# A change to a kernel

A Trainium2 kernel in raw Bass. Each change is traced through the code before it is run; then its result is given, and at the end why.

## The inputs

From the reference program:

~~~python
D_MODEL = 1024
BATCH = 1
SEQ = 1024
DEPTH = 2
PLE_DIM = 256
N_HEADS_DIFF = 4
DIFF_HEAD_DIM = 128
DIFF_HALF = DIFF_HEAD_DIM // 2
N_HEADS_FOX = 4
FOX_HEAD_DIM = 128
DIFF_W = N_HEADS_DIFF * DIFF_HEAD_DIM
FOX_W = N_HEADS_FOX * FOX_HEAD_DIM
MIX_W_EVEN = DIFF_W + FOX_W
EVEN_IN = 3 * DIFF_W + 3 * FOX_W + N_HEADS_FOX
Q_BLOCK = 128
GLA_HEADS = 4
GLA_DK = (D_MODEL // 2) // GLA_HEADS
GLA_DV = D_MODEL // GLA_HEADS
GLA_LOWRANK = 16
GLA_GATE_NORM = 16.0
GLA_CHUNK = 64
MIX_W_ODD = GLA_HEADS * GLA_DV
ODD_IN = 2 * GLA_HEADS * GLA_DK + 2 * GLA_HEADS * GLA_DV + GLA_LOWRANK
D_FF = 4 * D_MODEL
EPS = 1e-6
N_EVEN = (DEPTH + 1) // 2
N_ODD = DEPTH // 2
kernel_name = "hybrid_diff_fox_gla_trunk"
_drawn_inputs = setup_inputs
def setup_inputs(seed: int = 0) -> dict:
    key = jax.random.key(seed)
    ks = jax.random.split(key, 32)
    def nrm(k, shape, scale):
        return jax.random.normal(k, shape, jnp.float32) * scale
    def gain(k, shape):
        return 1.0 + 0.02 * jax.random.normal(k, shape, jnp.float32)
    return {
        "x": nrm(ks[0], (BATCH, SEQ, D_MODEL), 1.0),
        "p": nrm(ks[1], (DEPTH, BATCH, SEQ, PLE_DIM), 1.0),
        "norm_mix": gain(ks[2], (DEPTH, D_MODEL)),
        "norm_mlp": gain(ks[3], (DEPTH, D_MODEL)),
        "norm_ple": gain(ks[4], (DEPTH, D_MODEL)),
        "norm_final": gain(ks[5], (D_MODEL,)),
        "even_w_in": nrm(ks[6], (N_EVEN, D_MODEL, EVEN_IN), D_MODEL ** -0.5),
        "even_b_f": jax.random.uniform(ks[7], (N_EVEN, N_HEADS_FOX), jnp.float32, 1.0, 4.0),
        "lam_q1": nrm(ks[8], (N_EVEN, DIFF_HALF), 0.1),
        "lam_k1": nrm(ks[9], (N_EVEN, DIFF_HALF), 0.1),
        "lam_q2": nrm(ks[10], (N_EVEN, DIFF_HALF), 0.1),
        "lam_k2": nrm(ks[11], (N_EVEN, DIFF_HALF), 0.1),
        "diff_subln": gain(ks[12], (N_EVEN, DIFF_HEAD_DIM)),
        "even_w_o": nrm(ks[13], (N_EVEN, MIX_W_EVEN, D_MODEL), MIX_W_EVEN ** -0.5),
        "odd_w_in": nrm(ks[14], (N_ODD, D_MODEL, ODD_IN), D_MODEL ** -0.5),
        "odd_w_gk": nrm(ks[15], (N_ODD, GLA_LOWRANK, GLA_HEADS * GLA_DK), GLA_LOWRANK ** -0.5),
        "odd_b_gk": nrm(ks[16], (N_ODD, GLA_HEADS * GLA_DK), 0.1),
        "gla_onorm": gain(ks[17], (N_ODD, GLA_DV)),
        "odd_w_o": nrm(ks[18], (N_ODD, MIX_W_ODD, D_MODEL), MIX_W_ODD ** -0.5),
        "w_up": nrm(ks[19], (DEPTH, D_MODEL, D_FF), D_MODEL ** -0.5),
        "w_down": nrm(ks[20], (DEPTH, D_FF, D_MODEL), D_FF ** -0.5),
        "w_ple_gate": nrm(ks[21], (DEPTH, D_MODEL, D_MODEL), D_MODEL ** -0.5),
        "w_ple_proj": nrm(ks[22], (DEPTH, PLE_DIM, D_MODEL), PLE_DIM ** -0.5),
    }
def setup_inputs(seed=0):
    import zlib
    import numpy as np
    out = dict(_drawn_inputs(seed))
    spreads = {}
    factors = {'norm_ple': 49.634,
     'norm_final': 7.282,
     'lam_k1': 8.0,
     'lam_q2': 8.0,
     'diff_subln': 5.114,
     'odd_b_gk': 3.101,
     'gla_onorm': 30.901,
     'norm_mlp': 2.786}
    for name, (base, spread) in spreads.items():
        noise = np.random.default_rng([zlib.crc32(name.encode()), seed]).standard_normal(out[name].shape)
        drawn = base * np.exp(spread * noise) if base else spread * noise
        out[name] = __import__('jax').numpy.asarray(drawn.astype(out[name].dtype))
    for name, factor in factors.items():
        out[name] = (out[name] * factor).astype(out[name].dtype)
    return out
~~~

## The kernel

This version passes the check below. Parts that the changes do not touch are left out, as marked.

~~~python
from contextlib import ExitStack
import concourse.bass as bass
from concourse import mybir
from concourse.alu_op_type import AluOpType as ALU
F32 = mybir.dt.float32
F32R = mybir.dt.float32r
I32 = mybir.dt.int32
ACT = mybir.ActivationFunctionType
AX = mybir.AxisListType.X
ds = bass.ds
P = 128
D = 1024
SEQ = 1024
KT = D // P
HALF = SEQ // 2
# ... lines 16 to 27 left out
DIFF_HEADS = 4
GLA_HEADS = 4
# ... lines 30 to 35 left out
SIG_GATE1 = SIG_MIX1 + 4 * GLA_HEADS
LAM_INIT = 0.8 - 0.6 * 1.0
MASKED = -1.0e30
LOW_ROW = 32
GATE_ROWS = LOW_ROW + DIFF_HEADS
SUB_LAG = DIFF_HEADS
O_ORDER = [0, 1, 2, 4, 5, 6, 3, 7]
# ... lines 43 to 49 stand in the diff
    def __init__(self, counts, units):
        left = KT * units - sum(counts)
        assert left >= 0, left
        self.counts = list(counts[:-1]) + [counts[-1] + left]
        self.units = units
    def complete(self, point):
        return sum(self.counts[:point]) // KT
# ... lines 57 to 66 left out
class Idx:
    def __init__(self, c, terms=()):
        self.c, self.terms = c, tuple(terms)
    def __add__(self, n):
        if isinstance(n, Idx):
            return Idx(self.c + n.c, self.terms + n.terms)
        return Idx(self.c + n, self.terms)
    def times(self, m):
        return Idx(self.c * m, [(k * m, r) for k, r in self.terms])
    def half(self):
        return Idx(self.c // 2, [(k // 2, r) for k, r in self.terms])
    @property
    def parity(self):
        assert all(k % 2 == 0 for k, _ in self.terms)
        return self.c % 2
    def at(self, add=0):
        v = self.c + add
        for k, r in self.terms:
            v = r * k + v
        return v
    def cols(self, n, scale=None, add=0):
        s = self.times(n if scale is None else scale)
        return ds(s.at(add), n)
class Chain:
    def __init__(self, eng, sem):
        self.eng, self.sem, self.base, self.n = eng, sem, Idx(0), 0
    def link(self, ins):
        self.n += 1
        ins.then_inc(self.sem, 1)
        self.eng.wait_ge(self.sem, self.base.at(self.n))
    def enter(self, reg, steps, start=0):
# ... lines 98 to 115 left out
PLAN = [plan_layer(0), plan_layer(1)]
# ... lines 117 to 168 left out
def build_trunk(nc, x_t, p_t, panels, folds, gains, b_f, lam_vec, g_sub, w_gk, b_gk, g_on, out_t):
# ... lines 170 to 173 left out
    with ctx:
# ... lines 175 to 183 left out
        def sb(name, shape, dt=F32):
            return ctx.enter_context(nc.sbuf_tensor(name, shape, dt))
        def sem(name):
            return ctx.enter_context(nc.semaphore(name))
# ... lines 188 to 192 left out
        a_hi, a_lo, p_raw, pp = m["a_hi"], m["a_lo"], m["p_raw"], m["pp"]
# ... lines 194 to 209 left out
        b_hi, b_lo, o_raw, pt_hi, pt_lo = m["b_hi"], m["b_lo"], m["o_raw"], m["pt_hi"], m["pt_lo"]
# ... lines 211 to 224 left out
        wraw = sb("wraw", [P, 2, KT, P])
        whi = sb("whi", [P, 2, KT, P], F32R)
        wlo = sb("wlo", [P, 2, KT, P], F32R)
        rstd = sb("rstd", [P, SEQ])
        m = overlay([("sumsq", [P, 2, HALF], F32)],
                    [("q2_rest", [P, SEQ], F32R)])
        sumsq, q2_rest = m["sumsq"], m["q2_rest"]
        m = overlay([("zt", [P, 2, HALF], F32), ("zs", [P, 2, HALF], F32)],
                    [("cm", [P, SEQ], F32R), ("q1_rest", [P, SEQ], F32R)])
        zt, zs, cm, q1_rest = m["zt"], m["zs"], m["cm"], m["q1_rest"]
        ones = sb("ones", [P, P])
# ... lines 236 to 241 left out
        gcol = sb("gcol", [P, 7 * KT])
# ... lines 243 to 253 left out
        SEL = 36
        EB = 40
        EPSC = 60
        MARK = 50
        gemm_ps = ctx.enter_context(nc.psum_tensor("gemm_ps", [P, 2, HALF], F32))
        s_ps = ctx.enter_context(nc.psum_tensor("s_ps", [P, 2, SEQ], F32))
# ... lines 260 to 268 left out
        w_loaded = [sem("w_loaded0"), sem("w_loaded1")]
        w_hi_ready, w_lo_ready = sem("w_hi_ready"), sem("w_lo_ready")
        unit_ready, unit_free = sem("unit_ready"), sem("unit_free")
        x_hi_ready, x_lo_ready = sem("x_hi_ready"), sem("x_lo_ready")
        sq_ready, sq_added = sem("sq_ready"), sem("sq_added")
        norm_sum, norm_ms, norm_root = sem("norm_sum"), sem("norm_ms"), sem("norm_root")
# ... lines 275 to 293 left out
        h_spilled, p_loaded, out_stored = sem("h_spilled"), sem("p_loaded"), sem("out_stored")
        p_hi_ready, p_lo_ready = sem("p_hi_ready"), sem("p_lo_ready")
        sig_ready, h_ready, o_gated = sem("sig_ready"), sem("h_ready"), sem("o_gated")
        final_ready, final_gp = sem("final_ready"), sem("final_gp")
# ... lines 298 to 358 left out
        def late_part(name, kk):
# ... lines 360 to 364 left out
            if name == "T4" and kk < 2:
                return zt[:, kk]
            return hid_raw[:, {("T2", 3): 0, ("T3", 3): 1, ("T4", 2): 2, ("T4", 3): 0}[name, kk]]
        def piece(o, half):
            return h[:, o, half_cols(half)]
        def taken_at(layer, s, j):
            return BLOCKS * SUBS * layer + TAKEN.index((s, j)) + 1
        def t_made(layer, s, name):
# ... lines 373 to 378 stand in the diff
        def _(sp):
            def load_panel(p):
                if not (isinstance(p.at(), int) and p.at() < 2):
                    sp.wait_ge(w_lo_ready, p.at(-1))
                sp.dma_start(wraw[:, p.parity].rearrange("p k m -> p (k m)"),
                             panels[p.cols(1)].rearrange("a p n -> p (a n)")).then_inc(w_loaded[p.parity], 16)
            def load_panels(first, count):
# ... lines 386 to 388 left out
                with sp.Fori(0, count // 2) as i:
                    for s in range(2):
                        load_panel(Idx(first + s, [(2, i)]))
            for layer, st in enumerate(PLAN):
                if layer == 0:
                    sp.dma_start(h[:, 0, half_cols(1)], x_t[0, :, half_cols(1)]).then_inc(x_loaded[0], 16)
                    load_panel(Idx(0))
                    load_panel(Idx(1))
                    for o in range(2, KT, 2):
                        sp.dma_start(h[:, o], x_t[o]).then_inc(x_loaded[o], 16)
# ... lines 399 to 401 left out
                def wo_and_residual(o, first):
                    if first and layer == 1:
                        sp.wait_ge(gla_o, GLA_HEADS * NQT)
                        sp.wait_ge(h_spilled, 16 * KT)
# ... lines 406 to 408 left out
                    if first and layer == 0:
                        sp.wait_ge(scores_ready, task(Idx(HEADS - 1), NQT - 1, 0, False).at(1))
                    if not (first and layer == 1):
                        residual(o, first)
                def residual(o, first):
                    src = x_t if layer == 0 else h_dram
                    for s in range(2):
                        if not (first and layer == 0):
                            sp.wait_ge(h_loaded[s], (o.half() + 4 * layer).times(16).at())
# ... lines 418 to 420 left out
                if layer == 0:
                    sp.wait_ge(o_evacuated, 4 * HEADS + 1)
                with sp.Fori(1, KT // 2) as i:
                    wo_and_residual(Idx(0, [(2, i)]), False)
                def load_raw(n):
# ... lines 426 to 432 left out
                    first, size = fold_offset(layer, n), P * pieces_of(n)
# ... lines 434 to 437 left out
                def store(n, i, src, count, stored):
                    sp.wait_ge(hid_ready, 4 * (UPS * layer + n) + count)
                    sp.dma_start(hid_dram[n, i], src).then_inc(stored, 16)
                def load_hidden(s, name):
                    if s == 0:
                        sp.wait_ge(up_lo_ready, len(UP_LO) * (layer + 1))
                        sp.wait_ge(up_t3_ready, 4 * (layer + 1))
                    elif name == "B11":
                        sp.wait_ge(hid_lo_ready, taken_at(layer, s - 1, X_BLOCK.index("T2")))
                        sp.wait_ge(t_ready, t_made(layer, s - 1, "T4"))
                    else:
                        last = {"B12": "T3", "B22": "B22", "B21": "T4"}[name]
                        sp.wait_ge(hid_lo_ready, taken_at(layer, s - 1, X_BLOCK.index(last)))
# ... lines 451 to 453 left out
                    sp.wait_ge(stored, 16 * (number + 1))
                    sp.dma_start(hid_raw[:, B_RAW[name]], hid_dram[s, B_RAW[name]]).then_inc(raw_loaded[name], 16)
# ... lines 456 to 472 left out
                for n in range(UPS, TURNS):
                    s = n - UPS + 2
                    if n + 2 < TURNS:
                        load_raw(n + 2)
                    if s < SUBS:
                        for name in ("B11", "B12", "B22", "B21"):
# ... lines 479 to 493 stand in the diff
                nc.tensor.matmul(out, hi_w, hi_x, start=start, stop=False, skip_group_check=True)
                nc.tensor.matmul(out, hi_w, lo_x, start=False, stop=False, skip_group_check=True)
                return nc.tensor.matmul(out, lo_w, hi_x, start=False, stop=stop, skip_group_check=True)
            def norm_sums(n, out=s_ps[:, 0]):
                for half in range(2):
                    pe.wait_ge(sq_added, 16 * n + 15 + half)
                    nc.tensor.matmul(out[:, half_cols(half)], ones[:], sumsq[:, half], start=True,
                                     stop=True).then_inc(norm_sum, 1)
            def unit(p, half, hi, lo, x_base=None, k_order=range(KT), places=range(KT), half_major=False):
                s, u = p.parity, p.times(2) + half
                if 0 in places:
                    if half == 0:
                        pe.wait_ge(w_lo_ready, p.at(1))
                    if not (isinstance(u.at(), int) and u.at() < 2):
                        pe.wait_ge(unit_free, u.at(-1))
# ... lines 509 to 514 left out
                if KT - 1 in places:
                    last.then_inc(unit_ready, 1)
# ... lines 517 to 529 left out
            def stage(p, count, hi, lo, x_base=None, norm=None, k_order=range(KT), begun=0, half_major=False):
                if x_base is not None:
                    for s in range(2):
                        first = s == 0
                        panel(p + s, hi, lo, x_base if first else None, norm if first else None,
                              k_order if first else range(KT), begun if first else 0, half_major)
                    p, count = p + 2, count - 2
                with pe.Fori(0, count // 2) as i:
                    for s in range(2):
                        panel(p + Idx(s, [(2, i)]), hi, lo)
            def attention(hd, diff, share):
# ... lines 541 to 548 left out
                def scores(i, mp):
# ... lines 550 to 552 left out
                    for c0 in range(0, keys, HALF):
# ... lines 554 to 557 left out
                        if diff:
                            k_both = k_pair[mp][:, c0:c1]
                            nc.tensor.matmul(out, q_twice[mp][:, qs], k_both, start=True, stop=False,
                                             skip_group_check=True)
                            nc.tensor.matmul(out, q_rest[mp][:, qs], k_both, start=False, stop=False,
                                             skip_group_check=True)
# ... lines 564 to 702 left out
            def rest_of_layer(layer):
# ... lines 704 to 717 left out
                def fold_turn(n):
                    t, count = turn_of(layer, n), pieces_of(n)
                    down = n >= UPS
                    for j, (_, _, name, start) in enumerate(FOLD):
                        out = BANKS[n % 2][name]
                        pe.wait_ge(blk_lo_ready, BLOCKS * t + j + 1)
                        if j == 0 and n == 1:
                            pe.wait_ge(unit_free, 2 * st["gate"])
                            pe.wait_ge(norm_ms, 2 * (st["norm"] + 1) + 2)
# ... lines 727 to 751 left out
                for j in range(4):
                    p = st["ple"] + j
                    s = p % 2
                    pe.wait_ge(w_lo_ready, p + 1)
# ... lines 756 to 760 left out
                    for e in range(2):
                        if j:
                            pe.wait_ge(unit_free, 2 * p + e - 1)
                        for b in range(2):
                            for k in range(2):
                                o = k * HALF + (2 * e + b) * P
                                last = product(s_ps[:, 1 - e, half_cols(b)], wh[:, o:o + P], wl[:, o:o + P],
                                               a_hi[:, 4 + k, half_cols(half)], a_hi[:, 6 + k, half_cols(half)],
# ... lines 769 to 775 stand in the diff
                if k == KT - 1:
                    norm_sums(st["norm"])
                for p in range(2):
                    if k == 0:
                        pe.wait_ge(w_lo_ready, p + 1)
                    for half in range(2):
                        pe.wait_ge(x_lo_ready, 2 * k + half + 1)
                        out = gemm_ps[:, half] if p == 0 else to_ps[:, half_cols(half)]
                        last = product(out, whi[:, p, k], wlo[:, p, k], a_hi[:, k, half_cols(half)],
                                       a_lo[:, k, half_cols(half)], k == 0, k == KT - 1)
                        if k == KT - 1:
                            last.then_inc(unit_ready, 1)
            pe.wait_ge(ph_ready, 1)
            for n, out in enumerate((s_ps[:, 1], gemm_ps[:].rearrange("p h n -> p (h n)"))):
                p = st["heads"] + 1 + n
                pe.wait_ge(w_lo_ready, p + 1)
                if n:
                    pe.wait_ge(unit_free, 2)
                for half in range(2):
                    for k in range(KT):
                        last = product(out[:, half_cols(half)], whi[:, p % 2, k], wlo[:, p % 2, k],
                                       a_hi[:, k, half_cols(half)], a_lo[:, k, half_cols(half)], k == 0, k == KT - 1)
                    last.then_inc(unit_ready, 1)
# ... lines 799 to 803 left out
            st = PLAN[1]
            panel(Idx(st["mix"]), a_hi, a_lo, Idx(st["x_mix"]), st["norm"])
            gk_sums(Idx(0))
            p = Idx(st["heads"])
            for j in range(4):
                panel(p + j, a_hi, a_lo)
            gla_head(Idx(0), GLA_SHARE[8], p + 4, p + 1, True)
            with pe.Fori(1, GLA_HEADS - 1) as i:
                hd = Idx(0, [(1, i)])
                gla_head(hd, GLA_SHARE[12], hd.times(6) + (st["heads"] + 2), hd.times(6) + (st["heads"] - 1), True)
# ... lines 814 to 820 stand in the diff
            gp.dma_start(gcol[:], gains).then_inc(gains_loaded, 16)
            gp.dma_start(colc[:, GSUB:GSUB + 1], g_sub).then_inc(const_loaded, 16)
            gp.dma_start(colc[0:GATE_ROWS, BF:BF + 1], b_f).then_inc(const_loaded, 16)
            gp.dma_start(colc[:, BGK:BGK + GLA_HEADS], b_gk).then_inc(const_loaded, 16)
            gp.dma_start(colc[:, GON:GON + 2], g_on).then_inc(const_loaded, 16)
            gp.dma_start(wgk_all[:], w_gk).then_inc(const_loaded, 16)
            gp.dma_start(lam_in, lam_vec.rearrange("a n -> (a n)").partition_broadcast(P)).then_inc(const_loaded, 16)
            steps.link(nc.gpsimd.memset(ident[:], 0.0))
            steps.link(nc.gpsimd.affine_select(out=ident[:], in_=ident[:], compare_op=ALU.not_equal, fill=1.0,
                                               base=0, pattern=[[-1, P]], channel_multiplier=1))
            steps.link(nc.gpsimd.memset(colc[:, SEL:SEL + DIFF_HEADS], 0.0))
            for row in (0, LOW_ROW):
                sel = colc[:, SEL:SEL + DIFF_HEADS]
                steps.link(nc.gpsimd.affine_select(out=sel, in_=sel, compare_op=ALU.not_equal, fill=1.0, base=-row,
                                                   pattern=[[-1, DIFF_HEADS]], channel_multiplier=1))
            steps.link(nc.gpsimd.memset(mask_f, 0.0))
            nc.gpsimd.affine_select(out=mask_f, in_=mask_f, compare_op=ALU.is_ge, fill=MASKED,
                                    base=0, pattern=[[-1, P]], channel_multiplier=1).then_inc(gp_const, 1)
            def add_squares(n, o, half):
                a = o.times(2) + (16 * n + half)
                gp.wait_ge(sq_ready, a.at(1))
                return a
            def tile_squares(n, o, first):
                for half in range(2):
                    a = add_squares(n, o, half)
                    if first:
                        if n >= 1:
                            gp.wait_ge(norm_sum, 2 * n)
                        nc.gpsimd.tensor_copy(sumsq[:, half], zs[:, half]).then_inc(sq_added, 1)
                    else:
                        gp.wait_ge(sq_added, a.at(-1))
                        nc.gpsimd.tensor_tensor(sumsq[:, half], sumsq[:, half], zs[:, half],
                                                ALU.add).then_inc(sq_added, 1)
            def all_squares(n, after=None):
                tile_squares(n, Idx(0), True)
                if after:
                    after(Idx(0))
                with gp.Fori(1, KT) as o:
                    tile_squares(n, Idx(0, [(1, o)]), False)
                    if after:
                        after(Idx(0, [(1, o)]))
# ... lines 862 to 876 left out
            for layer, st in enumerate(PLAN):
# ... lines 878 to 929 left out
                def t3_lo(kk):
                    gp.wait_ge(up_hi_ready, len(UP_ORDER) * layer + UP_ORDER.index((4, kk)) + 1)
                    hi, lo = up_block(4, kk)
                    nc.gpsimd.tensor_tensor(lo, late_part("T3", kk), hi, ALU.subtract).then_inc(up_t3_ready, 1)
# ... lines 934 to 953 left out
                for n in range(TURNS):
# ... lines 955 to 971 left out
                    if n == LAST - 1:
                        for o in range(2):
                            tile_squares(st["norm"] + 2, Idx(o), o == 0)
                for o in range(2, KT):
                    tile_squares(st["norm"] + 2, Idx(o), False)
                def spill(o):
# ... lines 978 to 991 stand in the diff
            A = nc.scalar.activation
            eps = colc[:, EPSC:EPSC + 1]
            def w_hi(p):
                if p.at() is not None and isinstance(p.at(), int) and p.at() >= PANELS:
                    return
                act.wait_ge(w_loaded[p.parity], p.half().times(16).at(16))
                if not (isinstance(p.at(), int) and p.at() < 2):
                    act.wait_ge(unit_ready, p.times(2).at(-2))
                A(whi[:, p.parity], wraw[:, p.parity], ACT.Copy).then_inc(w_hi_ready, 1)
            def finish(n, o, half, next_hi):
                a = o.times(2) + (16 * n + half)
                src = h[:, o.cols(1), half_cols(half)].rearrange("p a n -> p (a n)")
                if not (isinstance(a.at(), int) and a.at() < 2):
                    act.wait_ge(sq_added, a.at(-1))
                if next_hi is not None:
                    A(next_hi[:, o.cols(1), half_cols(half)].rearrange("p a n -> p (a n)"), src, ACT.Copy,
                      scale=gcol[:, o.cols(1, add=KT * n)]).then_inc(x_hi_ready, 1)
                A(zs[:, half], src, ACT.Square).then_inc(sq_ready, 1)
            def ln_exp_tables():
                nc.scalar.preload_act_table_set("natural_log_exp_and_others")
            def norm_root_of(n, src=s_ps[:, 0]):
                for half in range(2):
                    act.wait_ge(norm_sum, 2 * n + half + 1)
                    r = rstd[:, half_cols(half)]
                    A(r, src[:, half_cols(half)], ACT.Ln, scale=1.0 / D, bias=eps).then_inc(norm_ms, 1)
                    act.wait_ge(norm_ms, 2 * n + half + 1)
                    A(r, r, ACT.Exp, scale=-0.5).then_inc(norm_root, 1)
# ... lines 1019 to 1025 left out
            def split_k(hd, mp):
                act.wait_ge(unit_free, hd.times(6).at(6))
                own = map_rows(mp)
                A(k_pair[mp][own], k_raw[own], ACT.Copy)
            def split_q(mp):
                own = map_rows(mp)
                A(q_twice[mp][own], q_raw[own], ACT.Copy).then_inc(qk_hi_ready, 1)
            def second_q(mp):
                own, other = map_rows(mp), map_rows(1 - mp)
                A(q_twice[mp][other], q_raw[own], ACT.Copy).then_inc(q_second_ready, 1)
# ... lines 1036 to 1045 left out
            def split_gates(hd):
                A(cm[0:GATE_ROWS], c_row[0:GATE_ROWS], ACT.Copy,
                  scale=colc[0:GATE_ROWS, hd.cols(1, add=SEL - DIFF_HEADS)]).then_inc(cm_hi_ready, 1)
# ... lines 1049 to 1181 left out
            def rest_of_layer(layer):
# ... lines 1183 to 1256 left out
                def next_hi(o, half):
# ... lines 1258 to 1265 left out
                    A(b_hi[:, o, half_cols(half)], piece(o, half), ACT.Copy,
                      scale=g(st["norm"] + 2, o)).then_inc(x_hi_ready, 1)
# ... lines 1268 to 1298 left out
                for n in range(TURNS):
                    for j in range(BLOCKS):
# ... lines 1301 to 1324 left out
                        if n == LAST and j == 4:
                            act.wait_ge(fold_done, BLOCKS * turn_of(layer, LAST) + 3)
                            w_hi(Idx(st["gate"]))
# ... lines 1328 to 1331 left out
                w_hi(Idx(st["gate"] + 1))
                act.wait_ge(p_loaded, 16 * (layer + 1))
                A(a_hi[:, 4:6], p_raw[:], ACT.Copy).then_inc(p_hi_ready, 1)
                for o in range(KT):
                    for half in range(2):
                        tail_square(o, half)
                norm_root_of(st["norm"] + 2, to_ps)
                def sigmoid(p, o, half):
                    act.wait_ge(unit_free, p.times(2).at(half + 1))
                    act.wait_ge(sq_added, (o.times(2) + (16 * (st["norm"] + 3) + half)).at(-1))
                    A(zs[:, half], zt[:, half], ACT.Sigmoid).then_inc(sig_ready, 1)
# ... lines 1343 to 1354 stand in the diff
                for j in range(1, 5):
# ... lines 1356 to 1369 stand in the diff
            ln_exp_tables()
            w_hi(Idx(0))
            act.wait_ge(gains_loaded, 16)
            for o in range(KT):
                for half in range(2):
                    act.wait_ge(x_first if (o, half) == (0, 0) else x_loaded[o], 16)
                    finish(0, Idx(o), half, a_hi)
                if o == 0:
                    w_hi(Idx(1))
            act.wait_ge(gp_const, 1)
            A(ident_r[:], ident[:], ACT.Copy)
            A(mask_r[:], mask_f, ACT.Copy)
            act.wait_ge(const_ready, 1)
            A(negones_r[:], ones[:], ACT.Copy, scale=-1.0).then_inc(ph_ready, 1)
            w_hi(Idx(2))
            norm_root_of(0)
            act.wait_ge(const_ready, 2)
            A(colc[:, LAM1:LAM1 + 2], colc[:, LAM1:LAM1 + 2], ACT.Exp).then_inc(lam_exp, 1)
# ... lines 1388 to 1406 left out
            with act.Fori(1, GLA_HEADS - 1) as i:
# ... lines 1408 to 1413 left out
            act.wait_ge(unit_ready, 2 * st["wo"])
            for half in range(2):
                for o in range(KT):
                    if half == 0 and o == KT - 2:
                        output_gate(Idx(st["heads"] + 23), (1,))
                    if o == KT - 1:
                        act.wait_ge(o_gated, half + 1)
                    split_o(o_raw1, Idx(o), (half,))
# ... lines 1422 to 1427 stand in the diff
            V = nc.vector
            def w_lo(p):
                if isinstance(p.at(), int) and p.at() >= PANELS:
                    return
                dve.wait_ge(w_hi_ready, p.at(1))
                V.tensor_tensor(wlo[:, p.parity], wraw[:, p.parity], whi[:, p.parity],
                                ALU.subtract).then_inc(w_lo_ready, 1)
            def tile_of(t, o, half):
                return t[:, o.cols(1), half_cols(half)].rearrange("p a n -> p (a n)")
            def split_lo(n, o, half, x, hi, lo):
                dve.wait_ge(x_hi_ready, x.at(1))
                V.scalar_tensor_tensor(tile_of(lo, o, half), tile_of(h, o, half), gcol[:, o.cols(1, add=KT * n)],
                                       tile_of(hi, o, half), ALU.mult, ALU.subtract).then_inc(x_lo_ready, 1)
            def norm_scale(n):
                dve.wait_ge(norm_root, 2 * n + 2)
            def bank(half, rows=P):
                return gemm_ps[0:rows, half]
            def evacuate_raw(hd, u, src=None, weights=True):
# ... lines 1446 to 1448 left out
                dve.wait_ge(unit_ready, p.times(2).at(half + 1))
                dst = (q_raw, k_raw, v_t)[u // 2][:, half_cols(half)]
                if u < 2:
                    V.scalar_tensor_tensor(dst, src, colc[:, hd.cols(1, add=QS)],
                                           rstd[:, half_cols(half)], ALU.mult, ALU.mult).then_inc(unit_free, 1)
                else:
                    V.tensor_tensor(dst, src, rstd[:, half_cols(half)], ALU.mult).then_inc(unit_free, 1)
# ... lines 1456 to 1461 left out
            def q_rest_of(mp):
                own = map_rows(mp)
                V.tensor_tensor(q_rest[mp][own], q_raw[own], q_twice[mp][own],
                                ALU.subtract).then_inc(qk_lo_ready, 1)
# ... lines 1466 to 1617 left out
            def last_gates(p):
# ... lines 1619 to 1625 left out
                def gate(half):
                    dve.wait_ge(sig_ready, SIG_GATE1 - 2 + half + 1)
                    steps.link(V.tensor_tensor(zt[:, half], zt[:, half], zs[:, half], ALU.mult))
                    o = o_raw1[:, KT - 1, half_cols(half)]
                    V.scalar_tensor_tensor(o, o, colc[:, GON + 1:GON + 2], zt[:, half], ALU.mult,
                                           ALU.mult).then_inc(o_gated, 1)
                    dve.wait_ge(o_gated, half + 1)
# ... lines 1633 to 1644 left out
            def gla_head(hd, share, first, following):
# ... lines 1646 to 1701 left out
                V.tensor_tensor(dec[:].rearrange("p (c n) -> p c n", n=P),
                                b[:, :, P - 1:P].to_broadcast([P, NQT, P]), b, ALU.subtract).then_inc(dec_in, 1)
# ... lines 1704 to 1706 left out
                for c in range(NQT):
# ... lines 1708 to 1717 left out
                    V.tensor_copy(o_raw1[:, hd.times(2).cols(2, scale=1), c * P:(c + 1) * P],
                                  s_ps[:, c % 2, 0:DV].rearrange("p (t n) -> p t n", n=P)).then_inc(gla_o_free, 1)
# ... lines 1720 to 1729 left out
                steps.link(last)
                take(len(share.counts))
            def pairs(count, body, links=0):
                with dve.Fori(0, count // 2) as i:
                    steps.enter(i, links)
# ... lines 1735 to 1740 stand in the diff
                    return gcol[:, KT * n + o:KT * n + o + 1]
                def t_part(name, kk):
                    n, e, o = st["norm"] + 1, 2 * kk, 2 * kk + 1
                    done = 16 * layer
                    first, minus, col = {"T1": (piece(e, 1), G_PART, g(n, e)),
# ... lines 1746 to 1754 left out
                    V.scalar_tensor_tensor(late_part(name, kk), first, col, minus, ALU.mult,
                                           ALU.subtract).then_inc(up_t_ready, 1)
                def up_lo(j, kk):
                    name, (hi, lo) = X_BLOCK[j], up_block(j, kk)
                    dve.wait_ge(up_hi_ready, len(UP_ORDER) * layer + UP_ORDER.index((j, kk)) + 1)
                    if name in B_RAW:
                        o, half = 2 * kk + (name != "B11"), int(name == "B22")
                        V.scalar_tensor_tensor(lo, piece(o, half), g(st["norm"] + 1, o), hi, ALU.mult,
                                               ALU.subtract).then_inc(up_lo_ready, 1)
                    else:
                        V.tensor_tensor(lo, late_part(name, kk), hi, ALU.subtract).then_inc(up_lo_ready, 1)
                def w_blk_lo(n, j):
                    dve.wait_ge(blk_hi_ready, BLOCKS * turn_of(layer, n) + j + 1)
                    V.tensor_tensor(flat(blk(wlo, layer, n, j)), w_src(n, j), flat(blk(whi, layer, n, j)),
                                    ALU.subtract).then_inc(blk_lo_ready, 1)
# ... lines 1770 to 1773 left out
                def up_out(n, j):
# ... lines 1775 to 1778 left out
                    if j == 2:
                        dve.wait_ge(c11_stored, 16 * up)
                        if n == 0:
                            dve.wait_ge(norm_root, 2 * (st["norm"] + 1) + 2)
                        V.scalar_tensor_tensor(C11, b["A"], 0.0, rstd[:, half_cols(0)], ALU.max,
                                               ALU.mult).then_inc(fold_read, 1)
# ... lines 1785 to 1795 left out
                        V.tensor_tensor(C12[n % 2], b["D"], C12[n % 2], ALU.add).then_inc(fold_read, 1)
# ... lines 1797 to 1815 left out
                            V.tensor_copy(u2, b["A"]).then_inc(fold_read, 1)
                        else:
                            V.tensor_tensor(u2, b["A"], u2, ALU.add).then_inc(fold_read, 1)
# ... lines 1819 to 1834 left out
                        V.tensor_tensor(out, b["A" if j == 2 else "E" if j == 6 else "D"], out, ALU.add).then_inc(fold_read, 1)
# ... lines 1836 to 1918 left out
                w_lo(Idx(st["gate"] + 1))
                n = st["norm"] + 3
                dve.wait_ge(p_hi_ready, layer + 1)
                V.tensor_tensor(a_hi[:, 6:8], p_raw[:], a_hi[:, 4:6], ALU.subtract).then_inc(p_lo_ready, 1)
                norm_scale(n - 1)
                def gate_in(p, half):
                    dve.wait_ge(unit_ready, p.times(2).at(half + 1))
                    V.tensor_tensor(zt[:, half], bank(half), rstd[:, half_cols(half)], ALU.mult).then_inc(unit_free, 1)
                def gate_out(o, half):
                    g = o.times(2) + half
                    dve.wait_ge(sig_ready, g.at((0 if layer == 0 else SIG_GATE1) + 1))
                    steps.link(V.tensor_tensor(zt[:, half], zs[:, half], tile_of(pp, o, half), ALU.mult))
                    V.tensor_tensor(tile_of(h, o, half), tile_of(h, o, half), zt[:, half], ALU.add).then_inc(h_ready, 1)
# ... lines 1932 to 1938 stand in the diff
                        if half == 0:
                            next_lo(o + (-1), 1)
# ... lines 1941 to 1947 stand in the diff
                for j in range(4):
                    for e in range(2):
                        o = 4 * (j % 2) + 2 * e
                        dve.wait_ge(unit_ready, 2 * (st["ple"] + j) + e + 1)
                        V.tensor_copy(pp[:, o:o + 2, half_cols(j // 2)],
                                      s_ps[:, 1 - e].rearrange("p (a n) -> p a n", n=HALF)).then_inc(unit_free, 1)
                    w_lo(Idx(st["ple"] + j + 2))
                for half in range(2):
# ... lines 1956 to 1961 stand in the diff
                    for s in range(2):
                        gate(Idx(s, [(2, i)]))
                    steps.leave(KT // 2 - 2, 4)
                for o in (KT - 2, KT - 1):
                    gate(Idx(o))
                next_lo(Idx(KT - 1), 1)
            V.memset(ones[:], 1.0).then_inc(const_ready, 1)
# ... lines 1969 to 1971 left out
            steps.link(V.memset(colc[:, ONE:ONE + 1], 1.0))
            dve.wait_ge(gains_loaded, 16)
            w_lo(Idx(0))
            for o in range(KT):
                for half in range(2):
                    split_lo(0, Idx(o), half, Idx(2 * o + half), a_hi, a_lo)
                    dve.wait_ge(sq_ready, 2 * o + half + 1)
                    if o == 0:
                        V.tensor_copy(sumsq[:, half], zs[:, half]).then_inc(sq_added, 1)
                    else:
                        dve.wait_ge(sq_added, 2 * o + half - 1)
                        V.tensor_tensor(sumsq[:, half], sumsq[:, half], zs[:, half], ALU.add).then_inc(sq_added, 1)
# ... lines 1984 to 1997 left out
            for half in range(2):
                dve.wait_ge(unit_ready, half + 1)
                V.tensor_tensor(prob[0:F, 0, half_cols(half)], bank(half, F), rstd[0:F, half_cols(half)],
                                ALU.mult).then_inc(unit_free, 1)
            for u in range(2):
                evacuate_raw(Idx(0), u, to_ps[:, half_cols(u)])
            dve.wait_ge(unit_free, 2)
# ... lines 2005 to 2030 left out
            for half in range(2):
                dve.wait_ge(unit_ready, 2 * st["mix"] + half + 1)
                V.tensor_tensor(gl_t[0:LOWRANK, half_cols(half)], bank(half, LOWRANK), rstd[0:LOWRANK, half_cols(half)],
                                ALU.mult).then_inc(unit_free, 1)
# ... lines 2035 to 2037 left out
            steps.link(V.memset(resets[:], 1.0))
            steps.link(V.memset(resets[:, 0:SEQ:P], 0.0))
# ... lines 2040 to 2047 left out
            with dve.Fori(1, GLA_HEADS - 1) as i:
                hd = Idx(0, [(1, i)])
                links = 2 + 1 + 1 + 1 + 8
                steps.enter(i, links, 1)
                gla_head(hd, GLA_SHARE[12], hd.times(6) + (st["heads"] + 2), True)
                steps.leave(GLA_HEADS - 2, links)
# ... lines 2054 to 2065 stand in the diff
    from concourse.bass_utils import run_bass_kernel_spmd
    a = {k: np.asarray(v) for k, v in inputs.items()}
    def panel(w):
        k, n = w.shape
        return w.reshape(k // P, P, n // P, P).transpose(2, 1, 0, 3).reshape(n // P, P, -1)
    def padded(w):
# ... lines 2072 to 2079 left out
    def layer_tail(w_o, i):
        parts = [panel(w_o)]
        proj = a["w_ple_proj"][i].reshape(2, P, 2, HALF).transpose(2, 1, 0, 3).reshape(2, P, -1)
        gate = panel(a["w_ple_gate"][i])
# ... lines 2084 to 2096 left out
    def gate(hd):
        g = 4 * W + hd * DV
        return [cols(odd, g), cols(odd, g + P)]
# ... lines 2100 to 2120 left out
    args.append(nc.dram_tensor("out_t", [KT, P, SEQ], F32, kind="ExternalOutput").ap())
# ... lines 2122 to 2125 left out
~~~

## The check

Each version is built for the chip and then run in the instruction-level simulator with its race detector on. The run must end, and the outputs must be finite and agree with the reference within bounds. A version can fail by a data race, a semaphore race, a deadlock, NaN or inf, wrong values, a read of memory that it has not written, or a refusal by the build. The simulator fills memory that was never written with NaN and refuses most reads of bytes that still belong to an earlier tile.

## Change 1, to the kernel above

~~~diff
--- before.py
+++ after.py
@@ -43,7 +43,14 @@
 PANELS_MIX = 1 + 3 * HEADS
 PANELS_LAYER = PANELS_MIX + KT + 4 + KT
 PANELS = 2 * PANELS_LAYER
-FINAL_GP = 2
+LATE = 4
+GROUPS_LATE = [(0, HALF), (HALF, HALF // 2), (HALF + HALF // 2, HALF // 2)]
+LATE_UNITS = LATE * len(GROUPS_LATE)
+FIRST_LATE = PANELS - LATE
+LATE_SQUARES = 16 * 6 + 2 * (KT - LATE)
+SCALED = {7: (0, 1), 8: (2, 3), 9: (4, 5), 10: (6, 7)}
+def late_tile(k):
+    return (KT - LATE + k % LATE,) + GROUPS_LATE[k // LATE]
 GROUPS = [1 if i < 4 else 2 for i in range(NQT)]
 GROUPS_HEAD = sum(GROUPS)
 class Share:
@@ -373,6 +380,14 @@
             return 4 * (SUBS * layer + s) + T_COUNT[name]
         def turned(i, g, diff):
             return s_ps[:, i % 2, HALF:SEQ] if g and not diff else to_ps[:, 0:HALF]
+        def late_hi(k):
+            return a_hi[:, k]
+        def late_lo(k):
+            return a_hi[:, LATE + k]
+        def late_bank(n):
+            return s_ps[:, n // 2, n % 2 * HALF:n % 2 * HALF + GROUPS_LATE[n][1]]
+        def group_cols(t, n):
+            return t.rearrange("p h n -> p (h n)")[:, GROUPS_LATE[n][0]:sum(GROUPS_LATE[n])]
         def half_cols(half):
             return slice(half * HALF, (half + 1) * HALF)
         @block.sync
@@ -479,15 +494,12 @@
                             load_hidden(s, name)
                 sp.wait_ge(blk_lo_ready, BLOCKS * turn_of(layer, LAST))
                 load_panels(st["gate"], 4 + KT)
-            for half in range(2):
+            for n, (c, size) in enumerate(GROUPS_LATE):
                 for o in range(0, KT, 2):
-                    if o < KT - FINAL_GP:
-                        sp.wait_ge(final_ready, (KT - FINAL_GP) * half + o + 2)
-                    else:
-                        sp.wait_ge(final_gp, FINAL_GP * half + o - (KT - FINAL_GP) + 2)
-                    sp.dma_start(out_t[o:o + 2, :, half_cols(half)].rearrange("a p n -> p a n"),
-                                 h[:, o:o + 2, half_cols(half)]).then_inc(out_stored, 16)
-            sp.wait_ge(out_stored, 16 * KT)
+                    sp.wait_ge(final_ready, KT * n + o + 2)
+                    sp.dma_start(out_t[o:o + 2, :, c:c + size].rearrange("a p n -> p a n"),
+                                 h[:, o:o + 2, c:c + size]).then_inc(out_stored, 16)
+            sp.wait_ge(out_stored, 16 * KT // 2 * len(GROUPS_LATE))
         @block.tensor
         def _(pe):
             def product(out, hi_w, lo_w, hi_x, lo_x, start, stop):
@@ -769,7 +781,7 @@
                                                k == 0, k == 1)
                         last.then_inc(unit_ready, 1)
                 panel(Idx(st["gate"] + 5), b_hi, b_lo)
-                stage(Idx(st["gate"] + 6), KT - 2, b_hi, b_lo)
+                stage(Idx(st["gate"] + 6), KT - 2 - (LATE if layer else 0), b_hi, b_lo)
             st = PLAN[0]
             pe.wait_ge(const_ready, 1)
             for k in range(KT):
@@ -814,7 +826,29 @@
             gla_head(Idx(3), GLA_SHARE[6], Idx(st["heads"] + 20), Idx(st["heads"] + 17), False)
             panel(Idx(st["heads"] + 23), a_hi, a_lo)
             rest_of_layer(1)
-            norm_sums(6)
+            def late_sums(n):
+                last = n == len(GROUPS_LATE) - 1
+                size, out = GROUPS_LATE[n][1], late_bank(n)
+                pe.wait_ge(sq_added, LATE_SQUARES + LATE * (n + 1) - last)
+                ins = nc.tensor.matmul(out, ones[:], group_cols(sumsq[:], n), start=True, stop=not last,
+                                       skip_group_check=True)
+                if last:
+                    pe.wait_ge(sq_ready, LATE_SQUARES + LATE_UNITS)
+                    ins = nc.tensor.matmul(out, ones[:], zs[:, (LATE_UNITS - 1) % 2, 0:size], start=False, stop=True,
+                                           skip_group_check=True)
+                ins.then_inc(norm_sum, 1)
+            for k in range(LATE_UNITS):
+                _, c, size = late_tile(k)
+                pe.wait_ge(w_lo_ready, FIRST_LATE + k % LATE + 1)
+                pe.wait_ge(unit_free, 2 * FIRST_LATE + k - 1)
+                for kk in range(KT):
+                    w = slice(kk * P, (kk + 1) * P)
+                    last = product(gemm_ps[:, k % 2, 0:size], late_hi(k % LATE)[:, w], late_lo(k % LATE)[:, w],
+                                   b_hi[:, kk, c:c + size], b_lo[:, kk, c:c + size], kk == 0, kk == KT - 1)
+                last.then_inc(unit_ready, 1)
+                if k % LATE == 1 and k > LATE:
+                    late_sums(k // LATE - 1)
+            late_sums(len(GROUPS_LATE) - 1)
         @block.gpsimd
         def _(gp):
             steps = Chain(gp, g_step)
@@ -978,14 +1012,16 @@
                     gp.wait_ge(h_ready, o.times(2).at(2))
                     gp.dma_start(h_dram[o.cols(1)].rearrange("a p n -> p (a n)"),
                                  h[:, o.cols(1)].rearrange("p a n -> p (a n)")).then_inc(h_spilled, 16)
-                all_squares(st["norm"] + 3, spill if layer == 0 else None)
-            for half in range(2):
-                gp.wait_ge(norm_root, 2 * 6 + half + 1)
-                for o in range(KT - FINAL_GP, KT):
-                    out = h[:, o, half_cols(half)]
-                    steps.link(nc.gpsimd.tensor_tensor(out, out, rstd[:, half_cols(half)], ALU.mult))
-                    nc.gpsimd.tensor_scalar(out, out, gcol[:, 6 * KT + o:6 * KT + o + 1], None,
-                                            ALU.mult).then_inc(final_gp, 1)
+                if layer == 0:
+                    all_squares(st["norm"] + 3, spill)
+            for o in range(KT - LATE):
+                tile_squares(6, Idx(o), o == 0)
+            for k in range(LATE_UNITS - 1):
+                n, size = k // LATE, late_tile(k)[2]
+                gp.wait_ge(sq_ready, LATE_SQUARES + k + 1)
+                gp.wait_ge(sq_added, LATE_SQUARES + k)
+                out = group_cols(sumsq[:], n)
+                nc.gpsimd.tensor_tensor(out, out, zs[:, k % 2, 0:size], ALU.add).then_inc(sq_added, 1)
         @block.scalar
         def _(act):
             steps = Chain(act, a_step)
@@ -1343,12 +1379,13 @@
                 def finish_gated(o, half):
                     act.wait_ge(h_ready, o.times(2).at(16 * layer + half + 1))
                     finish(st["norm"] + 3, o, half, a_hi if layer == 0 else None)
-                def gate(o):
+                def gate(o, weights=True):
                     p = o + (st["gate"] + 4)
                     for half in range(2):
                         sigmoid(p, o, half)
                         finish_gated(o, half)
-                    w_hi(p + 2)
+                    if weights:
+                        w_hi(p + 2)
                 w_hi(Idx(st["gate"] + 2))
                 for half in range(2):
                     sigmoid(Idx(st["gate"]), Idx(0), half)
@@ -1356,14 +1393,44 @@
                     w_hi(Idx(st["gate"] + 2 + j))
                 for half in range(2):
                     finish_gated(Idx(0), half)
-                gate(Idx(1))
-                with act.Fori(1, KT // 2 - 1) as i:
-                    for s in range(2):
-                        gate(Idx(s, [(2, i)]))
-                for o in (KT - 2, KT - 1):
-                    gate(Idx(o))
-                ln_exp_tables()
-                norm_root_of(st["norm"] + 3)
+                if layer == 0:
+                    gate(Idx(1))
+                    with act.Fori(1, KT // 2 - 1) as i:
+                        for s in range(2):
+                            gate(Idx(s, [(2, i)]))
+                    for o in (KT - 2, KT - 1):
+                        gate(Idx(o))
+                    ln_exp_tables()
+                    norm_root_of(st["norm"] + 3)
+                else:
+                    for o in range(1, KT - LATE):
+                        gate(Idx(o), o == 1)
+                        if o > 1:
+                            late_w_hi(o - 2)
+            def late_w_hi(k):
+                n = FIRST_LATE + k
+                act.wait_ge(w_loaded[n % 2], 16 * (n // 2 + 1))
+                act.wait_ge(unit_ready, 2 * (PLAN[1]["ple"] + 4))
+                A(late_hi(k), wraw[:, n % 2].rearrange("p k m -> p (k m)"), ACT.Copy).then_inc(w_hi_ready, 1)
+            def late_gates():
+                for k in range(LATE_UNITS):
+                    o, c, size = late_tile(k)
+                    act.wait_ge(unit_free, 2 * FIRST_LATE + k + 1)
+                    act.wait_ge(sq_added, LATE_SQUARES + k - 1)
+                    A(zs[:, k % 2, 0:size], zt[:, k % 2, 0:size], ACT.Sigmoid).then_inc(sig_ready, 1)
+                    if k + 2 < LATE:
+                        late_w_hi(k + 2)
+                    act.wait_ge(h_ready, 16 + 2 * (KT - LATE) + k + 1)
+                    A(zs[:, k % 2, 0:size], h[:, o, c:c + size], ACT.Square).then_inc(sq_ready, 1)
+                    if k == LATE + 2 or k == LATE_UNITS - 1:
+                        ln_exp_tables()
+                        for n in (0,) if k == LATE + 2 else range(1, len(GROUPS_LATE)):
+                            c, size = GROUPS_LATE[n]
+                            r = rstd[:, c:c + size]
+                            act.wait_ge(norm_sum, 2 * 6 + n + 1)
+                            A(r, late_bank(n), ACT.Ln, scale=1.0 / D, bias=eps).then_inc(norm_ms, 1)
+                            act.wait_ge(norm_ms, 2 * 6 + n + 1)
+                            A(r, r, ACT.Exp, scale=-0.5).then_inc(norm_root, 1)
             act.dma_start(h[:, 0, half_cols(0)], x_t[0, :, half_cols(0)]).then_inc(x_first, 16)
             for o in range(1, KT, 2):
                 act.dma_start(h[:, o], x_t[o]).then_inc(x_loaded[o], 16)
@@ -1422,6 +1489,7 @@
                 if half == 0:
                     w_hi(Idx(st["heads"] + 25))
             rest_of_layer(1)
+            late_gates()
         @block.vector
         def _(dve):
             steps = Chain(dve, v_step)
@@ -1735,6 +1803,11 @@
                     for s in range(2):
                         body(Idx(s, [(2, i)]))
                     steps.leave(count // 2, links)
+            def late_w_lo(k):
+                n = FIRST_LATE + k
+                dve.wait_ge(w_hi_ready, n + 1)
+                V.tensor_tensor(late_lo(k), wraw[:, n % 2].rearrange("p k m -> p (k m)"), late_hi(k),
+                                ALU.subtract).then_inc(w_lo_ready, 1)
             def rest_of_layer(layer):
                 st = PLAN[layer]
                 def g(n, o):
@@ -1932,7 +2005,7 @@
                 def next_lo(o, half):
                     if layer == 0:
                         split_lo(n, o, half, o.times(2) + (PLAN[1]["x_mix"] + half), a_hi, a_lo)
-                def gate(o):
+                def gate(o, weights=True):
                     p = o + (st["gate"] + 4)
                     for half in range(2):
                         gate_in(p, half)
@@ -1941,7 +2014,8 @@
                         else:
                             next_lo(o, 0)
                         gate_out(o, half)
-                    w_lo(p + 2)
+                    if weights:
+                        w_lo(p + 2)
                 for half in range(2):
                     gate_in(Idx(st["gate"]), half)
                 w_lo(Idx(st["gate"] + 2))
@@ -1956,6 +2030,12 @@
                     gate_out(Idx(0), half)
                     if half == 1:
                         next_lo(Idx(0), 0)
+                if layer == 1:
+                    for o in range(1, KT - LATE):
+                        gate(Idx(o), o == 1)
+                        if o > 1:
+                            late_w_lo(o - 2)
+                    return
                 gate(Idx(1))
                 with dve.Fori(1, KT // 2 - 1) as i:
                     steps.enter(i, 4, 1)
@@ -2054,12 +2134,27 @@
             gla_head(Idx(3), GLA_SHARE[6], p + 20, False)
             last_gates(p + 23)
             rest_of_layer(1)
-            for half in range(2):
-                dve.wait_ge(norm_root, 2 * 6 + half + 1)
-                for o in range(KT - FINAL_GP):
-                    out = h[:, o, half_cols(half)]
-                    V.scalar_tensor_tensor(out, out, gcol[:, 6 * KT + o:6 * KT + o + 1], rstd[:, half_cols(half)],
+            def final(n, tiles):
+                c, size = GROUPS_LATE[n]
+                dve.wait_ge(norm_root, 2 * 6 + n + 1)
+                for o in tiles:
+                    out = h[:, o, c:c + size]
+                    V.scalar_tensor_tensor(out, out, gcol[:, 6 * KT + o:6 * KT + o + 1], rstd[:, c:c + size],
                                            ALU.mult, ALU.mult).then_inc(final_ready, 1)
+            for k in range(LATE_UNITS):
+                o, c, size = late_tile(k)
+                z, out = zt[:, k % 2, 0:size], h[:, o, c:c + size]
+                dve.wait_ge(unit_ready, 2 * FIRST_LATE + k + 1)
+                V.tensor_tensor(z, gemm_ps[:, k % 2, 0:size], rstd[:, c:c + size], ALU.mult).then_inc(unit_free, 1)
+                if k + 2 < LATE:
+                    late_w_lo(k + 2)
+                dve.wait_ge(sig_ready, SIG_GATE1 + 2 * (KT - LATE) + k + 1)
+                steps.link(V.tensor_tensor(z, zs[:, k % 2, 0:size], pp[:, o, c:c + size], ALU.mult))
+                V.tensor_tensor(out, out, z, ALU.add).then_inc(h_ready, 1)
+                if k in SCALED:
+                    final(0, SCALED[k])
+            for n in range(1, len(GROUPS_LATE)):
+                final(n, range(KT))
 def kernel(**inputs):
     import numpy as np
     import concourse.bacc as bacc
~~~

### Trace

1. The hunks in order.
- Constants: LATE=4, GROUPS_LATE=[(0,512),(512,256),(768,256)], LATE_UNITS=12, FIRST_LATE=PANELS-4, LATE_SQUARES=96+8=104, SCALED, late_tile.
- Helpers: late weights in a_hi[:,0..3] (hi) and a_hi[:,4..7] (lo); sums in s_ps.
- sync: 12 output DMAs counted by final_ready and out_stored.
- tensor: layer 1's stage shortened; 12 late units in gemm_ps; late_sums.
- gpsimd: layer 1's all_squares replaced, final scaling removed, 11 late adds into sumsq.
- scalar: gates 1..3 in layer 1, late_w_hi, late_gates.
- vector: late_w_lo, an early return in layer 1, the late loop, final.

2. Panel numbering. The gate uses `p = o + (st["gate"] + 4)`, with o=0 at gate and PLE at gate+1..gate+4. A layer ends with 4+KT=12 panels, so gate=PANELS-12 and FIRST_LATE=gate+8, which is o=4. The shortened stage is `KT - 2 - 4`=2 panels, gate+6 and gate+7 (o=2,3), in one Fori trip. late_tile(k) gives o=4+k%4, so o=4 pairs with late weight 0. Agreed.

3. Weight splits. ACT's j loop ends at w_hi(gate+6), and gate(1) does gate+7. `late_w_hi(o - 2)` then does gate+8 and gate+9, and late_gates k=0,1 does gate+10 and gate+11. DVE follows the same order: w_lo(ple+3+2)=gate+6, gate(1) gives gate+7, then late 0,1,2,3. w_hi_ready and w_lo_ready stay one per panel. The load of gate+10 waits for w_lo_ready gate+9, reached by late_w_lo(0) after DVE's gate(2). The load of gate+11 needs late_w_lo(1), after gate(3). Could ACT k=0 and DVE k=0 wait on each other? DVE increments unit_free first, ACT's sigmoid runs, late_w_hi(2) runs, late_w_lo(2) runs, and only then does DVE wait for sig_ready. No cycle.

4. Does writing a_hi destroy live bytes? a_hi[:,4:8] is the PLE moving operand. `act.wait_ge(unit_ready, 2 * (PLAN[1]["ple"] + 4))` covers all eight PLE units, and DVE comes behind w_hi_ready n+1. The overlay of a_hi, a_lo, p_raw and pp is left out. Layer 0 helps: there finish writes a_hi[:,o] while pp[o+1..7] is still unread, so pp cannot lie in a_hi[:,0:7]; PLE products also read a_hi[:,4:8] while pp is being filled, so pp lies clear of those four tiles. p_raw is last read by the p_lo subtract, before PLE. Each late tile is written once and read three times. The layout `p k m -> p (k m)` matches columns kk*P to (kk+1)*P.

5. PE units. Unit k waits for w_lo_ready FIRST_LATE+k%4+1 and unit_free 2F+k-1 (F is FIRST_LATE). Bank k%2 was last read by unit k-2, whose release makes the count 2F+k-1. For k=0 this is 2F-1, which is the release of unit 2F-2. For k=11 it is 2F+10. DVE waits for unit_ready 2F+k+1. Output is 512 or 256 columns, inside one 2 KiB bank. b_hi and b_lo have no new writer.

6. Squares. tile_squares(6, o) for o=0..3 counts sq_ready and sq_added to 96+8=104, with `norm_sum, 2 * n`=12 guarding sumsq. Late add k waits for sq_ready 105+k and sq_added 104+k, then makes 105+k. ACT reuses zs[:,k%2] at sq_added 103+k, which is the completion of add k-2: k=0 needs 103 (o=3, half 0), k=6 needs 109, k=11 needs 114. All exist although add 11 is absent. Sigmoid and Square share zs: Square waits for h_ready 16+8+k+1, after DVE's product has read the sigmoid.

7. late_sums. After PE k=5, n=0 needs sq_added 108, units 0..3. After k=9, n=1 needs 112. At the end n=2 needs 116-1=115, adds through k=10, and the missing square 11 comes from zs[:,1,0:256] after sq_ready 116. Its start/stop pair is True then False, so the sum accumulates as the Trainium skill's PSUM page describes. gpsimd meanwhile writes only other columns of sumsq. The banks are s_ps[:,0,0:512], s_ps[:,0,512:768] and s_ps[:,1,0:256]: three different banks, so ACT's Ln on n=0 does not meet PE's write for n=1. The PLE use of s_ps was released by unit_free long before.

8. Is rstd overwritten too early? At k=6 ACT rewrites rstd[:,0:512]. DVE units 0..3 are its readers, and ACT has passed unit_free 2F+7. At k=11 it rewrites 512:1024 after unit_free 2F+12, past every reader. norm_sum and norm_ms start from 12, and their waits are 13, 14, 15. Safe.

9. Can the k=6 pause deadlock? ACT needs norm_sum 13, which PE issues after unit 5, needing unit_free 2F+4 and sq_added 108. Both come from steps before ACT k=6. DVE k=7 does its h add first, which needs only ACT's k=7 sigmoid, then final(0) waits for norm_root 13, already given at ACT k=6. PE's late_sums(1) needs Square 7, which needs h_ready of k=7, incremented before final. At the end ACT k=11 waits for norm_sum 14 and 15; PE's last wait is sq_ready 116, given before that. No cycle.

10. zt and h. DVE at k writes zt[:,k%2], last read by the add of k-2. That add made h_ready, on which ACT's Square k-2 waits before sigmoid k-1, and DVE has since waited for sigmoid k-1. sig_ready waits SIG_GATE1+8+k+1, continuing gate_out's 2o+half+1. The product into z is closed by steps.link before the add. final(0) scales columns 0:512, whose squares were all taken before norm_root 13; later units touch columns from 512 up. In layer 1 the chain simply continues in straight code after `return`, with no loop base to leave.

11. Output. final_ready: SCALED gives tiles 0,1 / 2,3 / 4,5 / 6,7 for group 0, total 8, then 16 and 24. SP waits 8n+o+2, in that order. out_stored: 12 DMAs make 192, and `16 * KT // 2 * 3`=192. final_gp is declared and unused, harmless. Any other use of FINAL_GP would be in lines left out; none is printed.

12. Table sets. After `ln_exp_tables()` at k=6, sigmoid is needed again at k=7. The Trainium skill's ScalarE page says a back-end pass puts a load before every activation needing one, and the gates already follow Ln/Exp from norm_root_of without a printed sigmoid preload.

13. Operands. gpsimd touches only SBUF; the DVE product has one PSUM input; fp32 ones times zs or sumsq is the form norm_sums uses; product receives the F32R tiles a_hi and b_hi as before. group_cols ends at 512, 768, 1024.

14. Weighing. No fault is found. The riskiest new access is the late weights' write into a_hi over PLE operands, closed by the unit_ready wait in late_w_hi; next is rstd at k=6, closed by unit_free 2F+7. What remains is the unprinted overlay. The forecast is that the version passes.

Verdict before the run: it passes the check (chance of passing: 87 in 100).

### Result

The version passed the check.

## Why change 1 passed

A near version failed with a data race:

~~~text
PsumBankConflict: PSUM bank conflict (core 0): Activation READ(s_ps) and the earlier PE WRITE(s_ps) both use PSUM bank 3, partitions 0-31, and nothing orders them: the earlier instruction is PE instruction #11451 and engine Activation is only synchronized with PE instructions through #11450.
Prior Instruction I-13672 :  PE Matmult wait:S[sq_added]>=115 out=[dt.float32@s_ps_set+768:[[2048, 128], [1, 256]]] in=[dt.float32@sumsq_set+768:[[1024, 128], [1, 256]], dt.float32@ones_set:[[128, 128], [1, 128]]] start_tensor_calc=True stop_tensor_calc=False tile_size=(128, 128) tile_position=(0, 0) 
[cut]
~~~

From that version to this one:

~~~diff
--- before.py
+++ after.py
@@ -385,4 +385,6 @@
         def late_lo(k):
             return a_hi[:, LATE + k]
+        def late_bank(n):
+            return s_ps[:, n // 2, n % 2 * HALF:n % 2 * HALF + GROUPS_LATE[n][1]]
         def group_cols(t, n):
             return t.rearrange("p h n -> p (h n)")[:, GROUPS_LATE[n][0]:sum(GROUPS_LATE[n])]
@@ -827,6 +829,5 @@
             def late_sums(n):
                 last = n == len(GROUPS_LATE) - 1
-                c, size = GROUPS_LATE[n]
-                out = s_ps[:, 0, c:c + size]
+                size, out = GROUPS_LATE[n][1], late_bank(n)
                 pe.wait_ge(sq_added, LATE_SQUARES + LATE * (n + 1) - last)
                 ins = nc.tensor.matmul(out, ones[:], group_cols(sumsq[:], n), start=True, stop=not last,
@@ -1428,5 +1429,5 @@
                             r = rstd[:, c:c + size]
                             act.wait_ge(norm_sum, 2 * 6 + n + 1)
-                            A(r, s_ps[:, 0, c:c + size], ACT.Ln, scale=1.0 / D, bias=eps).then_inc(norm_ms, 1)
+                            A(r, late_bank(n), ACT.Ln, scale=1.0 / D, bias=eps).then_inc(norm_ms, 1)
                             act.wait_ge(norm_ms, 2 * 6 + n + 1)
                             A(r, r, ACT.Exp, scale=-0.5).then_inc(norm_root, 1)
~~~

The easiest place to break was the end of the group sums. PE makes group 1's sum after unit 9 and group 2's after unit 11. ACT takes the `ACT.Ln` of groups 1 and 2 together at k=11. Before the group 1 read, ACT waits for `norm_sum` 14 and, earlier, for `unit_free` 2F+12. No other wait before that read reaches further into PE's stream. Those two cover PE through unit 11's last matmul, not `late_sums(2)`, which follows it directly. Nothing orders that write against the read of group 1.

`late_bank` makes this harmless. Group 0 is `s_ps[:, 0, 0:512]`, group 1 is `s_ps[:, 0, 512:768]` and group 2 is `s_ps[:, 1, 0:256]`, in three banks of 512 fp32.

The near version used `s_ps[:, 0, c:c + size]`, which put groups 1 and 2 in one bank. Its message names the PE write at `s_ps_set+768` with `sq_added]>=115`, the first matmul of `late_sums(2)`. ACT is synchronized only through the PE instruction just before it. The Activation read is group 1's Ln: group 0's sum lies in another bank, and group 2's Ln waits for `norm_sum` 15, which comes after this write.

The rule is in the Trainium skill's PSUM page and agrees with the message: two engines may not use one bank and quadrant at once, even at disjoint columns. The page gives an error and wrong data on the chip.

The trace in hindsight. Step 7 decided it by placing the three sums in three banks. Only one inference, in step 4, is unsound. Its example pair, "ACT's Ln on n=0 does not meet PE's write for n=1", was not the dangerous one: those groups already had separate banks in the near version. The pair at risk is Ln of group 1 against the write of group 2. Step 14 ranked a_hi and rstd as riskiest and left this out.

Step 4 rested on the left-out overlay and inferred pp's place; the pass supports it in the simulator. Its first inference does not hold alone: with pp[:, o] laid on a_hi[:, o], layer 0's `finish` would write a tile only after `gate_out` had read it. It takes the second argument, that PLE products read a_hi[:, 4:8] while pp is filled, to exclude that layout. Step 11 left other uses of `FINAL_GP` open, and the successful build settles that. Step 12 leaned on the ScalarE page for the table reload; the simulator pass does not settle it for the chip.

To carry over. When a PSUM result is split into groups that one engine reads while PE may write the next, compute each group's bank, not only its columns, and check which PE instruction the reader's wait covers.
